# A change to a kernel

A Trainium2 kernel in Tile. Each change is traced through the code before it is run; then its result is given, and at the end why.

## The inputs

From the reference program:

~~~python
D_MODEL = 2048
BATCH = 1
SEQ = 512
DEPTH = 2
CHUNK = 64
Q_BLOCK = 128
ROPE_THETA = 500000.0
NORM_EPS = 1e-6
NEG_INF = -1e30
PLE_DIM = 256
HEAD_DIM = 128
A_HEADS = 6
A_Q_RANK = 384
A_KV_RANK = 256
A_NOPE = 128
A_ROPE = 64
A_V = 128
A_WIDTH = A_HEADS * A_V
B_HEADS = 5
B_WIDTH = B_HEADS * HEAD_DIM
IDX_HEADS = 8
IDX_DIM = 64
TOPK_MAX = 256
C_HEADS = 5
C_QK = 64
C_V = 128
C_WIDTH = C_HEADS * C_V
D_MIX = A_WIDTH + B_WIDTH + C_WIDTH
IN_SPLITS = (A_Q_RANK, A_KV_RANK, A_ROPE, A_WIDTH,
             B_WIDTH, B_WIDTH, B_WIDTH, IDX_HEADS * IDX_DIM, IDX_DIM, IDX_HEADS, B_WIDTH,
             C_HEADS * 2 * C_QK, C_HEADS * 2 * C_QK, C_WIDTH, C_WIDTH)
D_IN = sum(IN_SPLITS)
kernel_name = "hybrid_mla_dsa_diff_streaming_block"
_drawn_inputs = setup_inputs
def setup_inputs(seed: int = 0) -> dict:
    key = jax.random.key(seed)
    ks = jax.random.split(key, 20)
    f32 = jnp.float32
    nrm = lambda k, shape, sc: jax.random.normal(k, shape, f32) * sc
    x = nrm(ks[0], (BATCH, SEQ, D_MODEL), 1.0)
    p = nrm(ks[1], (DEPTH, BATCH, SEQ, PLE_DIM), 1.0)
    start = jax.random.randint(ks[2], (BATCH, 1), 0, 64, dtype=jnp.int32) * CHUNK
    positions = (start + jnp.arange(SEQ, dtype=jnp.int32)[None, :]).astype(jnp.int32)
    return {
        "x": x,
        "p": p,
        "positions": positions,
        "w_in": nrm(ks[3], (DEPTH, D_MODEL, D_IN), D_MODEL ** -0.5),
        "w_uq": nrm(ks[4], (DEPTH, A_Q_RANK, A_HEADS * (A_NOPE + A_ROPE)), A_Q_RANK ** -0.5),
        "w_ukv": nrm(ks[5], (DEPTH, A_KV_RANK, A_HEADS * (A_NOPE + A_V)), A_KV_RANK ** -0.5),
        "w_o": nrm(ks[6], (DEPTH, D_MIX, D_MODEL), D_MIX ** -0.5),
        "norm_g": 1.0 + nrm(ks[7], (DEPTH, D_MODEL), 0.02),
        "q_norm_g": 1.0 + nrm(ks[8], (DEPTH, A_Q_RANK), 0.02),
        "kv_norm_g": 1.0 + nrm(ks[9], (DEPTH, A_KV_RANK), 0.02),
        "lam_q1": nrm(ks[10], (DEPTH, C_QK), 0.1),
        "lam_k1": nrm(ks[11], (DEPTH, C_QK), 0.1),
        "lam_q2": nrm(ks[12], (DEPTH, C_QK), 0.1),
        "lam_k2": nrm(ks[13], (DEPTH, C_QK), 0.1),
        "subln_g": 1.0 + nrm(ks[14], (DEPTH, C_V), 0.02),
        "w_ple": nrm(ks[15], (DEPTH, PLE_DIM, D_MODEL), PLE_DIM ** -0.5),
        "w_pg": nrm(ks[16], (DEPTH, D_MODEL, D_MODEL), D_MODEL ** -0.5),
        "final_g": 1.0 + nrm(ks[17], (D_MODEL,), 0.02),
    }
def setup_inputs(seed=0):
    import zlib
    import numpy as np
    out = dict(_drawn_inputs(seed))
    spreads = {}
    factors = {'norm_g': 3.819,
     'q_norm_g': 8.0,
     'kv_norm_g': 8.0,
     'lam_q1': 3.705,
     'lam_k1': 5.165,
     'subln_g': 8.0,
     'final_g': 7.986,
     'lam_q2': 8.0,
     'lam_k2': 3.418}
    for name, (base, spread) in spreads.items():
        noise = np.random.default_rng([zlib.crc32(name.encode()), seed]).standard_normal(out[name].shape)
        drawn = base * np.exp(spread * noise) if base else spread * noise
        out[name] = __import__('jax').numpy.asarray(drawn.astype(out[name].dtype))
    for name, factor in factors.items():
        out[name] = (out[name] * factor).astype(out[name].dtype)
    return out
~~~

## The kernel

This version passes the check below.

~~~python
import math
from contextlib import ExitStack
import numpy as np
import concourse.bass as bass
import concourse.tile as tile
from concourse import mybir
from concourse.masks import make_identity
from concourse._compat import with_exitstack
F32 = mybir.dt.float32
F32R = mybir.dt.float32r
BF16 = mybir.dt.bfloat16
I32 = mybir.dt.int32
AF = mybir.ActivationFunctionType
ALU = mybir.AluOpType
AX = mybir.AxisListType
PSUM = bass.MemoryType.PSUM
DEPTH, SEQ, D = 2, 512, 2048
KT = D // 128
NB = SEQ // 128
PLE = 256
EPS = 1e-6
NEG = -1e30
TAKEN = -3e38
A_H, B_H, C_H, I_H = 6, 5, 5, 8
SC_A = 192 ** -0.5
SC_B = 128 ** -0.5
SC_C = 64 ** -0.5
LAM_INIT = [0.8 - 0.6 * math.exp(-0.3 * i) for i in range(DEPTH)]
O_CQ, O_CKV, O_KR, O_GA = 0, 384, 640, 704
O_QB = O_GA + 768
O_KB, O_VB = O_QB + 640, O_QB + 1280
O_QI = O_QB + 1920
O_KI = O_QI + 512
O_WI = O_KI + 64
O_GB = O_WI + 8
O_QC = O_GB + 640
O_KC, O_VC, O_GC = O_QC + 640, O_QC + 1280, O_QC + 1920
def rope_order():
    first, freq = [], []
    for r in (0, 2, 1, 3):
        for second in (0, 1):
            for i in range(8):
                freq.append(4 * i + r)
                first.append(1 - second)
    return np.array(freq), np.array(first)
FREQ, FIRST = rope_order()
PERM_A = np.where(FIRST == 1, FREQ, FREQ + 32)
PERM_B = np.concatenate([np.where(FIRST[:32] == 1, FREQ[:32] // 2, FREQ[:32] // 2 + 16), np.arange(32, 128)])
PERM_C = np.concatenate([np.where(FIRST[:16] == 1, FREQ[:16] // 4, FREQ[:16] // 4 + 8), np.arange(16, 64)])
PERM_C2 = np.concatenate([PERM_C, PERM_C + 64])
SWAP = [i ^ 8 for i in range(32)]
def in_tiles():
    t = {}
    for j in range(3):
        t["cq", j] = O_CQ + 128 * j + np.arange(128)
    for j in range(2):
        t["ckv", j] = O_CKV + 128 * j + np.arange(128)
    t["krki", 0] = np.concatenate([O_KR + PERM_A, O_KI + PERM_C])
    for j in range(4):
        t["qi", j] = O_QI + 128 * j + PERM_C2
    for j in range(A_H):
        t["ga", j] = O_GA + 128 * j + np.arange(128)
    for j in range(B_H):
        t["qb", j] = O_QB + 128 * j + PERM_B
        t["kb", j] = O_KB + 128 * j + PERM_B
        t["gb", j] = O_GB + 128 * j + np.arange(128)
    for j in range(C_H):
        t["qc", j] = O_QC + 128 * j + PERM_C2
        t["kc", j] = O_KC + 128 * j + PERM_C2
        t["gc", j] = O_GC + 128 * j + np.arange(128)
    t["vb", 0] = O_VB + np.arange(384)
    t["vb", 1] = np.concatenate([O_VB + 384 + np.arange(256), O_WI + np.arange(8)])
    t["vc", 0] = O_VC + np.arange(384)
    t["vc", 1] = O_VC + 384 + np.arange(256)
    return t
IN_TILES = in_tiles()
IN_GROUPS = [
    [("cq", 0), ("cq", 1), ("cq", 2), ("krki", 0)],
    [("ckv", 0), ("ckv", 1), ("qi", 0), ("qi", 1)],
    [("vb", 1)],
    [("vc", 0)],
    [("vc", 1)],
    [("vb", 0)],
    [("qi", 2), ("qi", 3), ("qc", 0), ("kc", 0)],
    [("qc", 1), ("kc", 1), ("qc", 2), ("kc", 2)],
    [("qc", 3), ("kc", 3), ("qc", 4), ("kc", 4)],
    [("qb", 0), ("kb", 0), ("qb", 1), ("kb", 1)],
    [("qb", 2), ("kb", 2), ("qb", 3), ("kb", 3)],
    [("qb", 4), ("kb", 4), ("ga", 0), ("ga", 1)],
    [("ga", 2), ("ga", 3), ("ga", 4), ("ga", 5)],
    [("gc", 0), ("gc", 1), ("gc", 2), ("gc", 3)],
    [("gc", 4), ("gb", 0), ("gb", 1), ("gb", 2)],
    [("gb", 3), ("gb", 4)],
]
GROUP_COLS = [np.concatenate([IN_TILES[x] for x in g]) for g in IN_GROUPS]
N_SLOTS = 59
N_RAW = 8
N_TMP = 5
SHARE = 0.55
GAP = object()
MIX_ORDER = list(range(0, 6)) + list(range(11, 16)) + list(range(6, 11))
class Stream:
    def __init__(self, shapes):
        self.off, o = [], 0
        for kt, cols in shapes:
            self.off.append((o, kt, cols))
            o += 128 * kt * cols
        self.size = o
S_IN = Stream([(2, len(c)) for c in GROUP_COLS for _ in range(8)])
S_D = Stream([(2, 512) for _ in range(32)])
S_PLE = Stream([(2, 512) for _ in range(4)])
S_UQ = Stream([(kt, 384) for _ in range(3) for kt in (2, 1)])
S_UKV = Stream([(2, n) for _ in range(3) for n in (384, 128)])
CC_NG, CC_QG, CC_KVG, CC_SUB, CC_FIN = 0, 32, 38, 42, 44
N_CC = 60
def host_arrays(inputs):
    a = {k: np.asarray(v) for k, v in inputs.items()}
    def chunks(w, cols):
        k = w.shape[0] // 128
        x = w[:, cols].reshape(k // 2, 2, 128, len(cols))
        return x.transpose(0, 2, 1, 3).reshape(-1)
    w_in = np.stack([np.concatenate([chunks(a["w_in"][i], c) for c in GROUP_COLS]) for i in range(DEPTH)])
    def square(w):
        return np.stack([np.concatenate([chunks(w[i], np.arange(512 * g, 512 * g + 512)) for g in range(4)])
                         for i in range(DEPTH)])
    order = np.concatenate([128 * m + np.arange(128) for m in MIX_ORDER])
    w_o = square(a["w_o"][:, order])
    w_pg = square(a["w_pg"])
    w_ple = square(a["w_ple"])
    uq, ukv = [], []
    for i in range(DEPTH):
        q, kv = [], []
        for j in range(3):
            h = (2 * j, 2 * j + 1)
            cols = np.concatenate([192 * x + np.arange(128) for x in h] + [192 * x + 128 + PERM_A for x in h])
            x = a["w_uq"][i][:, cols].reshape(3, 128, 384)
            q += [x[:2].transpose(1, 0, 2).reshape(-1), x[2].reshape(-1)]
            cols = np.concatenate([256 * h[0] + np.arange(128)] + [256 * x + 128 + np.arange(128) for x in h])
            kv += [chunks(a["w_ukv"][i], cols), chunks(a["w_ukv"][i], 256 * h[1] + np.arange(128))]
        uq.append(np.concatenate(q))
        ukv.append(np.concatenate(kv))
    def col(g):
        return g.reshape(-1, 128).T
    cc = np.concatenate([col(a["norm_g"]), col(a["q_norm_g"]), col(a["kv_norm_g"]), col(a["subln_g"]),
                         col(a["final_g"])], axis=1)
    lam = np.stack([a["lam_q1"], a["lam_k1"], a["lam_q2"], a["lam_k2"]], axis=1).reshape(1, DEPTH * 256)
    base = (500000.0 ** (np.arange(32) / 32.0)).astype(np.float32)
    inv = (np.float32(1.0) / base).astype(np.float32)
    rc = np.zeros((128, 8), np.float32)
    for half in range(2):
        s = slice(64 * half, 64 * half + 64)
        rc[s, 0] = inv[FREQ]
        rc[s, 1] = np.where(FIRST == 1, -1.0, 1.0)
    rc[:32, 2] = 1.0
    for half in range(2):
        rc[64 * half:64 * half + 16, 4] = 1.0
    rc[:, 3] = 1.0 - rc[:, 2]
    rc[:, 5] = 1.0 - rc[:, 4]
    c = np.ascontiguousarray
    return {
        "x": c(a["x"][0].T), "p": c(a["p"][:, 0].transpose(0, 2, 1)), "positions": c(a["positions"]),
        "w_in": w_in, "w_o": w_o, "w_pg": w_pg, "w_ple": w_ple,
        "w_uq": np.stack(uq), "w_ukv": np.stack(ukv), "cc": c(cc), "lam": c(lam), "rc": rc,
    }
@with_exitstack
def trunk(ctx: ExitStack, tc: tile.TileContext, t, out):
    nc = tc.nc
    PE, ACT, DVE, POOL = nc.tensor, nc.scalar, nc.vector, nc.gpsimd
    const = ctx.enter_context(tc.tile_pool(name="const", bufs=1))
    big = ctx.enter_context(tc.tile_pool(name="big", bufs=N_SLOTS))
    dram = ctx.enter_context(tc.tile_pool(name="dram", bufs=1, space=bass.MemoryType.DRAM))
    wts = ctx.enter_context(tc.tile_pool(name="wts", bufs=3))
    work = ctx.enter_context(tc.tile_pool(name="work", bufs=2))
    small = ctx.enter_context(tc.tile_pool(name="small", bufs=8))
    psum = ctx.enter_context(tc.tile_pool(name="psum", bufs=4, space=PSUM))
    def f32(ap):
        return ap.bitcast(F32)
    def slot(dt=F32):
        return big.tile([128, 512], dt, name="g", tag="g")
    def tmp():
        return work.tile([128, 512], F32, name="t", tag="t", bufs=N_TMP)
    def raw_slot(dt=F32):
        return big.tile([128, 512], dt, name="z", tag="z", bufs=N_RAW)
    def fetched():
        return work.tile([128, 512], F32, name="v", tag="v", bufs=2)
    def at():
        return psum.tile([128, 512], F32, name="at", tag="at")
    def pp():
        return psum.tile([128, 512], F32, name="pp", tag="pp")
    def sm(n=1):
        return small.tile([128, 4], F32, name="sm", tag="sm", bufs=16)[:, :n]
    identf = const.tile([128, 128], F32, name="identf")
    make_identity(nc, identf)
    identb = const.tile([128, 128], BF16, name="identb")
    DVE.tensor_copy(identb, identf)
    ones = const.tile([128, 2], F32R, name="ones")
    DVE.tensor_copy(ones, identf[:, 0:1].to_broadcast([128, 2]))
    DVE.tensor_scalar(ones, f32(ones), 0.0, 1.0, op0=ALU.mult, op1=ALU.add)
    maskb = const.tile([128, 64], BF16, name="maskb")
    DVE.memset(maskb, 0.0)
    DVE.memset(maskb[0:64], NEG)
    cc = const.tile([128, N_CC], F32, name="cc")
    nc.sync.dma_start(cc, t["cc"])
    rc = const.tile([128, 8], F32, name="rc")
    nc.sync.dma_start(rc, t["rc"])
    def split_into(hi, lo, src):
        ACT.activation(hi, src, AF.Copy)
        DVE.tensor_tensor(lo, src, f32(hi), op=ALU.subtract)
    TOP, LOW = slice(0, 64), slice(64, 128)
    def stack(y):
        res = []
        for a, b in ((TOP, LOW), (LOW, TOP)):
            o = slot(F32R)
            ACT.activation(o[a], y[a], AF.Copy)
            DVE.tensor_tensor(o[b], y[a], f32(o[a]), op=ALU.subtract)
            res.append(o)
        return res
    def twice(y, half, lo=None):
        a, b = (TOP, LOW) if half == 0 else (LOW, TOP)
        hi = slot(F32R)
        ACT.activation(hi[a], y[a], AF.Copy)
        ACT.activation(hi[b], y[a], AF.Copy)
        both = lo is None
        if both:
            lo = slot(F32R)
        DVE.tensor_tensor(lo[a], y[a], f32(hi[a]), op=ALU.subtract)
        if both:
            DVE.tensor_tensor(lo[b], y[a], f32(hi[a]), op=ALU.subtract)
        return hi, lo
    def split(src):
        hi, lo = slot(F32R), slot(F32R)
        split_into(hi, lo, src)
        return hi, lo
    acc = const.tile([128, 512], F32, name="acc")
    def add_square(src, first):
        if first:
            ACT.activation(acc, src, AF.Square)
        else:
            s = tmp()
            ACT.activation(s, src, AF.Square)
            POOL.tensor_tensor(acc, acc, s, op=ALU.add)
    def col_sums(parts):
        ps = at()
        for b in range(NB):
            for n, s in enumerate(parts):
                PE.matmul(ps[:, 2 * b:2 * b + 2], s[:, 128 * b:128 * b + 128], ones, start=(n == 0), stop=(n == 1))
        return ps[:, 0:2 * NB:2]
    def rsqrt(dst, src, n, size):
        DVE.tensor_scalar(dst[:, :n], src, 1.0 / size, EPS, op0=ALU.mult, op1=ALU.add)
        ACT.activation(dst[:, :n], dst[:, :n], AF.Sqrt)
        DVE.reciprocal(dst[:, :n], dst[:, :n])
    def spread(cols):
        ps = at()
        for b in range(NB):
            PE.transpose(ps[:, 128 * b:128 * b + 128], cols[:, b:b + 1].to_broadcast([128, 128]), identf)
        return ps
    def chunk(name, layer, stream, idx, gcols=None):
        off, kt, cols = stream.off[idx]
        raw = wts.tile([128, 1024], F32, name="wr", tag="wr")[:, :kt * cols]
        src = t[name]
        nc.sync.dma_start(raw, bass.AP(tensor=src.tensor, offset=src.offset + layer * stream.size + off,
                                       ap=[[kt * cols, 128], [1, kt * cols]]))
        res = []
        for k in range(kt):
            r = raw[:, k * cols:(k + 1) * cols]
            hi = wts.tile([128, 512], F32R, name="wh", tag="wh", bufs=4)[:, :cols]
            lo = wts.tile([128, 512], F32R, name="wl", tag="wl", bufs=4)[:, :cols]
            if gcols is None:
                ACT.activation(hi, r, AF.Copy)
                DVE.tensor_tensor(lo, r, f32(hi), op=ALU.subtract)
            else:
                g = gcols[k]
                ACT.activation(hi, r, AF.Copy, scale=g)
                DVE.scalar_tensor_tensor(lo, r, g, f32(hi), op0=ALU.mult, op1=ALU.subtract)
            res.append((hi, lo))
        return res
    def mm3(ps, l, r, start, stop):
        PE.matmul(ps, l[0], r[0], start=start, stop=False)
        PE.matmul(ps, l[0], r[1], start=False, stop=False)
        PE.matmul(ps, l[1], r[0], start=False, stop=stop)
    def mm2(ps, q, qs, hi, lo, n, half, start, stop):
        a = TOP if half == 0 else LOW
        PE.matmul(ps, q[:, qs], hi[:, :n], start=start, stop=False)
        PE.matmul(ps, q[a, qs], lo[a, :n], start=False, stop=stop)
    def mm_us(n):
        return max(0.107, n * 0.000422)
    def cut(x, s):
        return (x[0][:, s], x[1][:, s])
    streams, done = [], set()
    class Side:
        def __init__(self, gen, share):
            self.gen, self.share, self.budget, self.need, self.alive = gen, share, 0.0, None, True
            streams.append(self)
        def step(self):
            if not self.alive or (self.need is not None and self.need not in done):
                return False
            self.need = None
            got = next(self.gen, None)
            if got is None:
                self.alive = False
                return False
            if got is GAP:
                return False
            if isinstance(got, tuple):
                self.need = got
                return True
            self.budget -= got
            return True
    def pump(us):
        for s in streams:
            s.budget = min(s.budget + s.share * us, 4.0)
            while s.budget > 0 and s.step():
                pass
    def finish(key):
        while key not in done:
            for s in list(streams):
                s.step()
    def products(ps, src, us, load, one):
        nm = len(ps)
        for c in range(8):
            w = load(c)
            if c < 7:
                for k in range(2):
                    for m in range(nm):
                        one(m, w[k], src(2 * c + k), c == 0 and k == 0, False)
                    pump(3 * nm * us)
            else:
                for m in range(nm):
                    for k in range(2):
                        one(m, w[k], src(2 * c + k), False, k == 1)
                    if m % 2:
                        pump(12 * us)
            yield c
        yield ps
    def group_t(name, layer, stream, first, nm, src, gcol=None):
        ps = [pp() for _ in range(nm)]
        def load(c):
            g = None if gcol is None else [cc[:, gcol + 2 * c + k:gcol + 2 * c + k + 1] for k in range(2)]
            return chunk(name, layer, stream, first + c, g)
        def one(m, w, x, start, stop):
            mm3(ps[m], cut(w, slice(128 * m, 128 * m + 128)), x, start, stop)
        yield from products(ps, src, 0.216, load, one)
    def group_tok(name, layer, stream, first, n, src, gcol):
        ps = [pp() for _ in range(NB)]
        def load(c):
            return chunk(name, layer, stream, first + c, [cc[:, gcol + 2 * c + k:gcol + 2 * c + k + 1] for k in range(2)])
        def one(b, w, x, start, stop):
            mm3(ps[b][:, :n], cut(x, slice(128 * b, 128 * b + 128)), w, start, stop)
        yield from products(ps, src, mm_us(n), load, one)
    hs = {}
    def input_tile(k):
        while len(hs) < min(k + 4, KT):
            j = len(hs)
            tag = ("e", "th", "tl")[j // 2 % 3]
            raw = work.tile([128, 1280], F32, name="x", tag=tag, bufs=1)
            nc.sync.dma_start(raw[:, :1024].rearrange("p (k n) -> p k n", k=2),
                              t["x"][128 * j:128 * j + 256, :].rearrange("(k p) n -> p k n", k=2))
            for i in range(2):
                hs[j + i] = split(raw[:, 512 * i:512 * i + 512])
            for i in range(2):
                add_square(raw[:, 512 * i:512 * i + 512], j + i == 0)
        return hs[k]
    lam_c = const.tile([128, DEPTH], F32, name="lam_c")
    sub_c = const.tile([128, DEPTH], F32, name="sub_c")
    def lambdas():
        lamv = slot()
        nc.sync.dma_start(lamv, bass.AP(tensor=t["lam"].tensor, offset=t["lam"].offset, ap=[[0, 128], [1, 512]]))
        for i in range(DEPTH):
            d = sm(4)
            junk = slot()
            for j in range(2):
                o = 256 * i + 128 * j
                DVE.scalar_tensor_tensor(junk[:, :64], lamv[:, o:o + 64], 1.0, lamv[:, o + 64:o + 128],
                                         op0=ALU.mult, op1=ALU.mult, accum_out=d[:, j:j + 1])
            ACT.activation(d[:, 2:4], d[:, 0:2], AF.Exp)
            DVE.tensor_tensor(lam_c[:, i:i + 1], d[:, 2:3], d[:, 3:4], op=ALU.subtract)
            DVE.tensor_scalar(lam_c[:, i:i + 1], lam_c[:, i:i + 1], LAM_INIT[i], None, op0=ALU.add)
            DVE.tensor_scalar(sub_c[:, i:i + 1], cc[:, CC_SUB + i:CC_SUB + i + 1], 1.0 - LAM_INIT[i], None,
                              op0=ALU.mult)
    cosA = const.tile([128, 512], F32, name="cosA")
    sinA = const.tile([128, 512], F32, name="sinA")
    def angles():
        posi = work.tile([128, 512], I32, name="posi", tag="e", bufs=1)
        nc.sync.dma_start(posi, bass.AP(tensor=t["positions"].tensor, offset=t["positions"].offset,
                                        ap=[[0, 128], [1, 512]]))
        ang = slot()
        DVE.tensor_copy(ang, posi)
        DVE.tensor_scalar(ang, ang, rc[:, 0:1], None, op0=ALU.mult)
        magic = 1.5 * 2.0 ** 23
        for r, quarter in ((sinA, 0.0), (cosA, 0.25)):
            n = slot()
            DVE.tensor_scalar(n, ang, 1.0 / (2 * math.pi), quarter, op0=ALU.mult, op1=ALU.add)
            DVE.tensor_scalar(n, n, magic, magic, op0=ALU.add, op1=ALU.subtract)
            DVE.scalar_tensor_tensor(r, n, -6.28125, ang, op0=ALU.mult, op1=ALU.add)
            DVE.scalar_tensor_tensor(r, n, -1.93500518798828125e-3, r, op0=ALU.mult, op1=ALU.add)
            DVE.scalar_tensor_tensor(r, n, -3.0199159819567529e-7, r, op0=ALU.mult, op1=ALU.add)
            if quarter:
                DVE.tensor_scalar(r, r, math.pi / 2, None, op0=ALU.add)
            DVE.tensor_scalar(r, r, 3.1415925, -3.1415925, op0=ALU.min, op1=ALU.max)
            ACT.activation(r, r, AF.Sin)
        DVE.tensor_scalar(sinA, sinA, rc[:, 1:2], None, op0=ALU.mult)
    def table(kind, R):
        m = 2 if kind == "b" else 4
        c = work.tile([128, 512], F32, name="cos", tag="cos", bufs=1)
        s = work.tile([128, 512], F32, name="sin", tag="sin", bufs=1)
        DVE.tensor_scalar(c, cosA, rc[:, m:m + 1], rc[:, m + 1:m + 2], op0=ALU.mult, op1=ALU.add)
        DVE.tensor_tensor(c, c, R, op=ALU.mult)
        DVE.scalar_tensor_tensor(s, sinA, rc[:, m:m + 1], R, op0=ALU.mult, op1=ALU.mult)
        return c, s
    def rope(src, cs, rows=slice(0, 128), eng=POOL):
        a, b = tmp(), tmp()
        DVE.stream_shuffle(b[rows], src[rows], SWAP)
        eng.tensor_tensor(a[rows], src[rows], cs[0][rows], op=ALU.mult)
        POOL.tensor_tensor(b[rows], b[rows], cs[1][rows], op=ALU.mult)
        POOL.tensor_tensor(a[rows], a[rows], b[rows], op=ALU.add)
        return a
    BO = [128 * (i * (i + 1) // 2) for i in range(NB)]
    KO = [0, 512, 896, 1152]
    def soft(ps, n, scale, e):
        st = sm(4)
        DVE.tensor_reduce(st[:, 0:1], ps[:, :n], op=ALU.max, axis=AX.X)
        DVE.tensor_scalar(st[:, 1:2], st[:, 0:1], -scale, None, op0=ALU.mult)
        ACT.activation(e, ps[:, :n], AF.Exp, bias=st[:, 1:2], scale=scale, accum_out=st[:, 2:3])
        DVE.reciprocal(st[:, 3:4], st[:, 2:3])
        return st[:, 3:4]
    def causal(ps, i):
        PE.matmul(ps[:, 128 * i + 64:128 * i + 128], identb, maskb, start=False, stop=True)
    def attend(probs, v):
        th = work.tile([128, 1280], F32R, name="th", tag="th", bufs=1)
        tl = work.tile([128, 1280], F32R, name="tl", tag="tl", bufs=1)
        for kb in range(NB):
            n = 128 * (NB - kb)
            ps = at()
            for i in range(kb, NB):
                PE.transpose(ps[:, 128 * (i - kb):128 * (i - kb) + 128],
                             probs[:, BO[i] + 128 * kb:BO[i] + 128 * kb + 128], identf)
            split_into(th[:, KO[kb]:KO[kb] + n], tl[:, KO[kb]:KO[kb] + n], ps[:, :n])
            yield 0.107 * (NB - kb)
        yield GAP
        po = at()
        for kb in range(NB):
            s = slice(KO[kb], KO[kb] + 128 * (NB - kb))
            mm3(po[:, 128 * kb:], v(kb), (th[:, s], tl[:, s]), kb == 0, kb == NB - 1)
        attend.po = po
        yield 1.8
    def new_probs():
        return work.tile([128, 1280], F32, name="e", tag="e", bufs=1)
    h = None
    for L in range(DEPTH):
        done.clear()
        streams.clear()
        ng = CC_NG + 16 * L
        rcol = const.tile([128, 4], F32, name=f"rcol{L}")
        R = work.tile([128, 512], F32, name="R", tag="R", bufs=1)
        tabA = (cosA, sinA)
        tab = {}
        z = {}
        get_h = input_tile if L == 0 else h.__getitem__
        def factors():
            rsqrt(rcol, col_sums(split(acc)), 4, D)
            yield
            ACT.activation(R, spread(rcol), AF.Copy)
            tab["c"] = table("c", R)
            yield
        vdram = {k: dram.tile([128, NB, 640], F32, name=k + "_d", tag=k + "_d") for k in ("vb", "vc")}
        odram = {}
        raw = {}
        keys = {}
        wi = None
        def take(nm):
            nonlocal wi
            kind, j = nm
            if kind in ("vb", "vc"):
                c0, n = (0, 384) if j == 0 else (384, 256)
                for b in range(NB):
                    r = tmp()
                    ACT.activation(r[:, :n], z[nm][b][:, :n], AF.Copy, scale=rcol[:, b:b + 1])
                    nc.gpsimd.dma_start(vdram[kind][:, b, c0:c0 + n], r[:, :n])
                if nm == ("vb", 1):
                    wi = const.tile([128, NB, 8], F32, name=f"wi{L}")
                    for b in range(NB):
                        DVE.tensor_scalar(wi[:, b], z[nm][b][:, 256:264], rcol[:, b:b + 1], None, op0=ALU.mult)
            elif kind in ("ga", "gb", "gc"):
                gate(kind, j)
            else:
                raw[nm] = raw_slot()
                ACT.activation(raw[nm], z[nm], AF.Copy)
            done.add(nm)
        def value_parts(kind, x):
            r = fetched()
            nc.sync.dma_start(r.rearrange("p (b d) -> p b d", b=NB), vdram[kind][:, :, 128 * x:128 * x + 128])
            p = split(r)
            return lambda kb: cut(p, slice(128 * kb, 128 * kb + 128))
        def put_out(m, po):
            o = tmp()
            ACT.activation(o, po, AF.Copy)
            odram[m] = dram.tile([128, 512], F32, name=f"o{m}_d", tag=f"o{m}_d")
            nc.gpsimd.dma_start(odram[m], o)
            done.add(("out", m))
        def latents(kind, n, size, res):
            zs = [raw.pop((kind, j)) for j in range(n)]
            total = slot()
            for j in range(n):
                DVE.tensor_tensor(zs[j], zs[j], R, op=ALU.mult)
                s = tmp() if j else total
                ACT.activation(s, zs[j], AF.Square)
                if j:
                    POOL.tensor_tensor(total, total, s, op=ALU.add)
            yield GAP
            parts = split(total)
            yield GAP
            r = sm(4)
            rsqrt(r, col_sums(parts), 4, size)
            yield 0.9
            yield GAP
            rb = spread(r)
            for j in range(n):
                DVE.tensor_tensor(zs[j], zs[j], rb, op=ALU.mult)
                res.append(split(zs[j]))
            yield 0.5
        def shared_keys():
            y = raw.pop(("krki", 0))
            DVE.tensor_tensor(y[TOP], y[TOP], R[TOP], op=ALU.mult)
            y1 = rope(y, tabA, TOP)
            keys["r"] = twice(y1, 0)
            yield GAP
            y2 = rope(y, tab["c"], LOW)
            keys["i"] = twice(y2, 1)
            done.add(("keys", 0))
        def mla():
            cq, ckv = [], []
            yield ("cq", 2)
            yield from latents("cq", 3, 384, cq)
            yield ("krki", 0)
            yield from shared_keys()
            yield ("ckv", 1)
            yield from latents("ckv", 2, 256, ckv)
            yield GAP
            kr = keys["r"]
            for j in range(3):
                g = [cc[:, CC_QG + 3 * L + k:CC_QG + 3 * L + k + 1] for k in range(3)]
                w = chunk("w_uq", L, S_UQ, 2 * j, g[:2]) + chunk("w_uq", L, S_UQ, 2 * j + 1, g[2:])
                q = []
                for m in range(3):
                    ps = at()
                    for k in range(3):
                        mm3(ps, cut(w[k], slice(128 * m, 128 * m + 128)), cq[k], k == 0, k == 2)
                    q.append(split(ps) if m < 2 else stack(rope(ps, tabA, eng=DVE)))
                    yield 1.95
                g = [cc[:, CC_KVG + 2 * L + k:CC_KVG + 2 * L + k + 1] for k in range(2)]
                def nope_key(w):
                    ps = at()
                    for k in range(2):
                        mm3(ps, cut(w[k], slice(0, 128)), ckv[k], k == 0, k == 1)
                    return split(ps)
                w = chunk("w_ukv", L, S_UKV, 2 * j, g)
                kn = nope_key(w)
                yield 1.3
                vp = []
                for b2 in range(2):
                    ps = at()
                    for b in range(2):
                        bs = slice(128 * (2 * b2 + b), 128 * (2 * b2 + b) + 128)
                        for k in range(2):
                            mm3(ps[:, 256 * b:256 * b + 256], cut(ckv[k], bs), cut(w[k], slice(128, 384)),
                                k == 0, k == 1)
                    vp.append(split(ps))
                    yield 1.3
                for x in range(2):
                    if x:
                        kn = nope_key(chunk("w_ukv", L, S_UKV, 2 * j + 1, g))
                        yield 1.3
                    yield GAP
                    probs = new_probs()
                    for i in range(NB):
                        n = 128 * (i + 1)
                        ps = at()
                        qs = slice(128 * i, 128 * i + 128)
                        mm3(ps[:, :n], cut(q[x], qs), cut(kn, slice(0, n)), True, False)
                        mm2(ps[:, :n], q[2][x], qs, kr[0], kr[1], n, x, False, False)
                        causal(ps, i)
                        e = probs[:, BO[i]:BO[i] + n]
                        r = soft(ps, n, SC_A, e)
                        DVE.tensor_scalar(e, e, r, None, op0=ALU.mult)
                        yield 5 * mm_us(n)
                    yield GAP
                    def v(kb, x=x):
                        o = 256 * (kb % 2) + 128 * x
                        return cut(vp[kb // 2], slice(o, o + 128))
                    yield from attend(probs, v)
                    put_out(2 * j + x, attend.po)
        bias, score = {}, {}
        def indexer():
            yield ("vb", 1)
            yield ("keys", 0)
            ki = keys["i"]
            for x in range(I_H):
                if x % 2 == 0:
                    yield ("qi", x // 2)
                    q = stack(rope(raw.pop(("qi", x // 2)), tab["c"]))
                    yield GAP
                for i in range(1, NB):
                    n = 128 * (i + 1)
                    ps = at()
                    qs = slice(128 * i, 128 * i + 128)
                    mm2(ps[:, :n], q[x % 2], qs, ki[0], ki[1], n, x % 2, True, True)
                    rl = tmp()
                    ACT.activation(rl[:, :n], ps[:, :n], AF.Relu)
                    if x == 0:
                        score[i] = slot()
                        DVE.tensor_scalar(score[i][:, :n], rl[:, :n], wi[:, i, x:x + 1], None, op0=ALU.mult)
                    else:
                        DVE.scalar_tensor_tensor(score[i][:, :n], rl[:, :n], wi[:, i, x:x + 1], score[i][:, :n],
                                                 op0=ALU.mult, op1=ALU.add)
                    yield 2 * mm_us(n)
            done.add(("score", 0))
        def choose():
            yield ("score", 0)
            for i in range(1, NB):
                DVE.memset(score[i][0:64, 128 * i + 64:128 * i + 128], NEG)
            for _ in range(16):
                for i in range(1, NB):
                    n = 128 * (i + 1)
                    top = small.tile([128, 8], F32, name="top", tag="top", bufs=4)
                    DVE.max(top, score[i][:, :n])
                    DVE.match_replace(score[i][:, :n], top, score[i][:, :n], TAKEN)
                yield 2.7
            allowed = work.tile([128, 1152], BF16, name="bias", tag="bias", bufs=1)
            for i in range(1, NB):
                n = 128 * (i + 1)
                bias[i] = allowed[:, BO[i] - 128:BO[i] - 128 + n]
                DVE.tensor_scalar(bias[i][:, :n], score[i][:, :n], 0.5 * TAKEN, NEG, op0=ALU.is_gt, op1=ALU.mult)
            done.add(("bias", 0))
        csum = const.tile([128, 4 * C_H], F32, name=f"csum{L}")
        def diff_needs(x):
            return [("kc", x), ("vc", 0 if x < 3 else 1)]
        def diff_ready(x):
            q = stack(rope(raw.pop(("qc", x)), tab["c"]))
            y = rope(raw.pop(("kc", x)), tab["c"])
            kl = slot(F32R)
            return q, [twice(y, c, kl)[0] for c in range(2)], kl, value_parts("vc", x)
        def diff_probs(x, ops, probs):
            q, k, kl, _ = ops
            for i in range(NB):
                n = 128 * (i + 1)
                qs = slice(128 * i, 128 * i + 128)
                e = probs[:, BO[i]:BO[i] + n]
                e2 = tmp()[:, :n]
                rr = []
                for c in range(2):
                    ps = at()
                    mm2(ps[:, :n], q[c], qs, k[c], kl, n, c, True, False)
                    causal(ps, i)
                    rr.append(soft(ps, n, SC_C, (e, e2)[c]))
                DVE.tensor_scalar(e2, e2, rr[1], lam_c[:, L:L + 1], op0=ALU.mult, op1=ALU.mult)
                DVE.scalar_tensor_tensor(e, e, rr[0], e2, op0=ALU.mult, op1=ALU.subtract)
                yield 4 * mm_us(n)
        def diff_end(x, po):
            s = tmp()
            ACT.activation(s, po, AF.Square)
            parts = split(s)
            put_out(11 + x, po)
            return parts
        def diff_after(x, parts):
            DVE.tensor_copy(csum[:, 4 * x:4 * x + 4], col_sums(parts))
            if x == C_H - 1:
                rsqrt(csum, csum, 4 * C_H, 128)
                done.add(("csum", 0))
        def dsa_needs(x):
            return [("bias", 0), ("kb", x), ("vb", 0 if x < 3 else 1)]
        def dsa_ready(x):
            if x == 0:
                tab["b"] = table("b", R)
            q = split(rope(raw.pop(("qb", x)), tab["b"]))
            k = split(rope(raw.pop(("kb", x)), tab["b"]))
            return q, k, None, value_parts("vb", x)
        def dsa_probs(x, ops, probs):
            q, k = ops[:2]
            for i in range(NB):
                n = 128 * (i + 1)
                qs = slice(128 * i, 128 * i + 128)
                ps = at()
                mm3(ps[:, :n], cut(q, qs), cut(k, slice(0, n)), True, False)
                if i == 0:
                    causal(ps, i)
                else:
                    PE.matmul(ps[:, :n], identb, bias[i][:, :n], start=False, stop=True)
                e = probs[:, BO[i]:BO[i] + n]
                r = soft(ps, n, SC_B, e)
                DVE.tensor_scalar(e, e, r, None, op0=ALU.mult)
                yield 3 * mm_us(n) + n * 0.000422
        def dsa_end(x, po):
            put_out(6 + x, po)
        def heads():
            c = (diff_needs, diff_ready, diff_probs, diff_end, diff_after)
            b = (dsa_needs, dsa_ready, dsa_probs, dsa_end, lambda x, r: None)
            todo = [(c, x) for x in range(C_H)] + [(b, x) for x in range(B_H)]
            ops, after = None, None
            for n, (f, x) in enumerate(todo):
                if ops is None:
                    for key in f[0](x):
                        yield key
                    ops = f[1](x)
                    for _ in range(3):
                        yield GAP
                probs = new_probs()
                yield from f[2](x, ops, probs)
                if after is not None:
                    after()
                    yield 0.9
                yield GAP
                here, ops = ops, None
                yield from attend(probs, here[3])
                po = attend.po
                parts = f[3](x, po)
                after = lambda f=f, x=x, parts=parts: f[4](x, parts)
                if n + 1 < len(todo):
                    g, y = todo[n + 1]
                    if all(key in done for key in g[0](y)):
                        ops = g[1](y)
                yield GAP
            after()
        def mixers():
            yield from mla()
            yield from indexer()
            yield from heads()
        mixed = {}
        def gate(kind, x):
            m = {"ga": 0, "gb": 6, "gc": 11}[kind] + x
            s = tmp()
            DVE.tensor_tensor(s, z[kind, x], R, op=ALU.mult)
            ACT.activation(s, s, AF.Silu)
            finish(("out", m))
            o = fetched()
            nc.sync.dma_start(o, odram[m])
            if kind == "gc":
                finish(("csum", 0))
                rb = spread(csum[:, 4 * x:4 * x + 4])
                DVE.tensor_tensor(o, o, rb, op=ALU.mult)
                DVE.scalar_tensor_tensor(o, o, sub_c[:, L:L + 1], s, op0=ALU.mult, op1=ALU.mult)
            else:
                POOL.tensor_tensor(o, o, s, op=ALU.mult)
            hi, lo = (raw_slot if m in (9, 10) else slot)(F32R), (raw_slot if m in (8, 9, 10) else slot)(F32R)
            split_into(hi, lo, o)
            mixed[m] = (hi, lo)
        fac = factors()
        Side(mixers(), SHARE)
        Side(choose(), 0.7)
        for gi, names in enumerate(IN_GROUPS):
            if names[0][0] in ("vb", "vc"):
                gen = group_tok("w_in", L, S_IN, 8 * gi, len(IN_TILES[names[0]]), get_h, ng)
            else:
                gen = group_t("w_in", L, S_IN, 8 * gi, len(names), get_h, ng)
            for got in gen:
                if gi == 0 and L == 0 and got == 2:
                    angles()
                if gi == 0 and L == 0 and got == 4:
                    lambdas()
                if gi == 0 and got in (5, 6):
                    next(fac)
            if names[0][0] in ("vb", "vc"):
                z[names[0]] = got
            else:
                z.update(zip(names, got))
            for nm in names:
                take(nm)
        if L == 0:
            h = [hs[k] for k in range(KT)]
        mix = [mixed[m] for m in MIX_ORDER]
        pl = [work.tile([128, 1280], F32R, name="th", tag="th", bufs=1),
              work.tile([128, 1280], F32R, name="tl", tag="tl", bufs=1)]
        def embedding(g):
            if g == 0:
                for k in range(2):
                    r = tmp()
                    nc.sync.dma_start(r, t["p"][L, 128 * k:128 * k + 128, :])
                    split_into(pl[0][:, 512 * k:512 * k + 512], pl[1][:, 512 * k:512 * k + 512], r)
            w = chunk("w_ple", L, S_PLE, g)
            res = []
            for m in range(4):
                ps = at()
                for k in range(2):
                    s = slice(512 * k, 512 * k + 512)
                    mm3(ps, cut(w[k], slice(128 * m, 128 * m + 128)), (pl[0][:, s], pl[1][:, s]), k == 0, k == 1)
                res.append(ps)
            return res
        for g in range(4):
            for ps in group_t("w_o", L, S_D, 8 * g, 4, mix.__getitem__):
                if g == 3 and ps == 4:
                    ple = embedding(0)
            for m in range(4):
                k = 4 * g + m
                r = tmp()
                POOL.tensor_tensor(r, f32(h[k][0]), f32(h[k][1]), op=ALU.add)
                DVE.tensor_tensor(r, ps[m], r, op=ALU.add)
                split_into(h[k][0], h[k][1], r)
        mixed = mix = None
        new = []
        for g in range(4):
            for ps in group_t("w_pg", L, S_D, 8 * g, 4, h.__getitem__):
                if g and ps == 1:
                    ple = embedding(g)
            for m in range(4):
                k = 4 * g + m
                last = L == DEPTH - 1
                s, r = tmp(), slot() if last else tmp()
                ACT.activation(s, ps[m], AF.Sigmoid)
                DVE.tensor_tensor(s, s, ple[m], op=ALU.mult)
                POOL.tensor_tensor(r, f32(h[k][0]), f32(h[k][1]), op=ALU.add)
                DVE.tensor_tensor(r, r, s, op=ALU.add)
                add_square(r, k == 0)
                new.append(r if last else split(r))
        h = new
    rcol = const.tile([128, 4], F32, name="rcolF")
    rsqrt(rcol, col_sums(split(acc)), 4, D)
    R = work.tile([128, 512], F32, name="R", tag="R", bufs=1)
    ACT.activation(R, spread(rcol), AF.Copy)
    for k in range(KT):
        DVE.scalar_tensor_tensor(h[k], h[k], cc[:, CC_FIN + k:CC_FIN + k + 1], R, op0=ALU.mult, op1=ALU.mult)
        nc.sync.dma_start(out[128 * k:128 * k + 128, :], h[k])
def kernel(**inputs):
    import concourse.bacc as _bacc
    from concourse.bass_utils import run_bass_kernel_spmd as _run
    nc = _bacc.Bacc("TRN2", target_bir_lowering=False, num_devices=1)
    arrays, aps = {}, {}
    for name, a in host_arrays(inputs).items():
        arrays[f"in_{name}_dram"] = a
        aps[name] = nc.dram_tensor(f"in_{name}_dram", a.shape, mybir.dt.from_np(a.dtype), kind="ExternalInput").ap()
    out = nc.dram_tensor("out_0_dram", (D, SEQ), F32, kind="ExternalOutput").ap()
    with tile.TileContext(nc, schedule_with_timeline_sim=True) as tc:
        trunk(tc, aps, out)
    r = _run(nc, [arrays], core_ids=[0])
    return np.ascontiguousarray(r.results[0]["out_0_dram"].T).reshape(1, SEQ, D)
~~~

## The check

Each version is built for the chip and then run in the instruction-level simulator with its race detector on. The run must end, and the outputs must be finite and agree with the reference within bounds. A version can fail by a data race, a semaphore race, a deadlock, NaN or inf, wrong values, a read of memory that it has not written, or a refusal by the build. The simulator fills memory that was never written with NaN and refuses most reads of bytes that still belong to an earlier tile. Tile gives a tile its slot at its first write; tiles of one tag take their slots in the order in which the code first writes them, while other ready work may be reordered; a deadlock over slots is found when the kernel is built.

## Change 1, to the kernel above

~~~diff
--- before.py
+++ after.py
@@ -82,12 +82,12 @@
     [("vc", 1)],
     [("vb", 0)],
     [("qi", 2), ("qi", 3), ("qc", 0), ("kc", 0)],
-    [("qc", 1), ("kc", 1), ("qc", 2), ("kc", 2)],
-    [("qc", 3), ("kc", 3), ("qc", 4), ("kc", 4)],
+    [("ga", 0), ("ga", 1), ("qc", 1), ("kc", 1)],
+    [("qc", 2), ("kc", 2), ("qc", 3), ("kc", 3)],
+    [("ga", 2), ("ga", 3), ("qc", 4), ("kc", 4)],
     [("qb", 0), ("kb", 0), ("qb", 1), ("kb", 1)],
-    [("qb", 2), ("kb", 2), ("qb", 3), ("kb", 3)],
-    [("qb", 4), ("kb", 4), ("ga", 0), ("ga", 1)],
-    [("ga", 2), ("ga", 3), ("ga", 4), ("ga", 5)],
+    [("ga", 4), ("ga", 5), ("qb", 2), ("kb", 2)],
+    [("qb", 3), ("kb", 3), ("qb", 4), ("kb", 4)],
     [("gc", 0), ("gc", 1), ("gc", 2), ("gc", 3)],
     [("gc", 4), ("gb", 0), ("gb", 1), ("gb", 2)],
     [("gb", 3), ("gb", 4)],
@@ -96,7 +96,7 @@
 N_SLOTS = 59
 N_RAW = 8
 N_TMP = 5
-SHARE = 0.55
+SHARE, SHARE_HEADS = 0.55, 0.25
 GAP = object()
 MIX_ORDER = list(range(0, 6)) + list(range(11, 16)) + list(range(6, 11))
 class Stream:
@@ -723,29 +723,37 @@
         def mixers():
             yield from mla()
             yield from indexer()
+            main.share = SHARE_HEADS
             yield from heads()
-        mixed = {}
+        gated = {}
         def gate(kind, x):
             m = {"ga": 0, "gb": 6, "gc": 11}[kind] + x
             s = tmp()
             DVE.tensor_tensor(s, z[kind, x], R, op=ALU.mult)
             ACT.activation(s, s, AF.Silu)
             finish(("out", m))
-            o = fetched()
-            nc.sync.dma_start(o, odram[m])
+            r = fetched()
+            nc.sync.dma_start(r, odram[m])
+            o = slot()
             if kind == "gc":
                 finish(("csum", 0))
-                rb = spread(csum[:, 4 * x:4 * x + 4])
-                DVE.tensor_tensor(o, o, rb, op=ALU.mult)
+                DVE.tensor_tensor(o, r, spread(csum[:, 4 * x:4 * x + 4]), op=ALU.mult)
                 DVE.scalar_tensor_tensor(o, o, sub_c[:, L:L + 1], s, op0=ALU.mult, op1=ALU.mult)
             else:
-                POOL.tensor_tensor(o, o, s, op=ALU.mult)
-            hi, lo = (raw_slot if m in (9, 10) else slot)(F32R), (raw_slot if m in (8, 9, 10) else slot)(F32R)
-            split_into(hi, lo, o)
-            mixed[m] = (hi, lo)
+                POOL.tensor_tensor(o, r, s, op=ALU.mult)
+            gated[m] = o
+        mixed = []
+        def mix(k):
+            while len(mixed) < min(k + 5, KT):
+                j = len(mixed)
+                f = raw_slot if j < 2 else slot
+                hi, lo = f(F32R), f(F32R)
+                split_into(hi, lo, gated.pop(MIX_ORDER[j]))
+                mixed.append((hi, lo))
+            return mixed[k]
         fac = factors()
-        Side(mixers(), SHARE)
-        Side(choose(), 0.7)
+        main = Side(mixers(), SHARE)
+        Side(choose(), 0.37)
         for gi, names in enumerate(IN_GROUPS):
             if names[0][0] in ("vb", "vc"):
                 gen = group_tok("w_in", L, S_IN, 8 * gi, len(IN_TILES[names[0]]), get_h, ng)
@@ -766,7 +774,6 @@
                 take(nm)
         if L == 0:
             h = [hs[k] for k in range(KT)]
-        mix = [mixed[m] for m in MIX_ORDER]
         pl = [work.tile([128, 1280], F32R, name="th", tag="th", bufs=1),
               work.tile([128, 1280], F32R, name="tl", tag="tl", bufs=1)]
         def embedding(g):
@@ -785,7 +792,7 @@
                 res.append(ps)
             return res
         for g in range(4):
-            for ps in group_t("w_o", L, S_D, 8 * g, 4, mix.__getitem__):
+            for ps in group_t("w_o", L, S_D, 8 * g, 4, mix):
                 if g == 3 and ps == 4:
                     ple = embedding(0)
             for m in range(4):
@@ -794,7 +801,7 @@
                 POOL.tensor_tensor(r, f32(h[k][0]), f32(h[k][1]), op=ALU.add)
                 DVE.tensor_tensor(r, ps[m], r, op=ALU.add)
                 split_into(h[k][0], h[k][1], r)
-        mixed = mix = None
+        mixed = None
         new = []
         for g in range(4):
             for ps in group_t("w_pg", L, S_D, 8 * g, 4, h.__getitem__):
~~~

### Trace

1. The diff, hunk by hunk.
 - IN_GROUPS: the ga tiles move earlier and mix with qc, kc, qb, kb. It touches the `pp` banks, tag "z" (8 slots) and the order of `take`.
 - `SHARE_HEADS`: a constant, used as the main stream's share after the indexer.
 - `gate`: fetches into `r` (tag "v"), writes a new `o = slot()` (tag "g", 59 slots), and stores it in `gated[m]`. The hi/lo split leaves `gate`.
 - `mix(k)`: splits lazily, up to four tiles ahead of `k`; `raw_slot` if `j < 2`, else `slot`.
 - `main = Side(...)`, and choose's share becomes 0.37.
 - `group_t("w_o", ...)` takes `mix` as its source; the list `mix` is gone.
 - `mixed = None` replaces `mixed = mix = None`.

2. Group order: does every tile still appear once, with matching widths? ga 0 to 5 sit in groups 7, 7, 9, 9, 11, 11; qc/kc 1 to 4 in 7, 8, 8, 9; qb/kb 0 to 4 in 10, 10, 11, 12, 12. Each of these groups has four tiles of 128 columns, so `S_IN` and `host_arrays` follow, both being built from `GROUP_COLS`. This closes.

3. Can `finish(("out", m))` for an early ga loop for ever while emitting? Group 7 takes ga 0 after groups 0 and 1 have put cq, krki and ckv into `done`. `mla` yields only the keys `("cq", 2)`, `("krki", 0)`, `("ckv", 1)`. It therefore reaches every `put_out(2 * j + x, ...)`, and ga 0 to 5 need no more. For gc, heads need kc, vc, then `("bias", 0)`, kb and vb, all in groups before 13; csum comes in the first dsa head. This closes.

4. Names: `main` is read inside the generator `mixers`, whose body first runs at a pump, after `main = Side(...)`. `mix` closes over `mixed` and `gated`, and `mixed = None` runs after the last w_o group. The closures hold.

5. Operands of `gate`: `POOL.tensor_tensor(o, r, s, ...)` has all operands in SBUF. For gc, `DVE.tensor_tensor(o, r, spread(...), ...)` has one PSUM input, and the Trainium skill's PSUM page allows VectorE at most one. `r` is written by the DMA from `odram[m]`, which `put_out` writes before adding the `done` key. All bytes have a writer.

6. Tag "z": do raw tiles exceed 8? Group 8 adds qc2, kc2, qc3, kc3. The main stream receives about 41.5 × 0.25 ≈ 10 us per group and a diff head costs about 6 us, so pairs are popped as they come. choose costs 16 × 2.7 = 43.2 us and receives about 15 us per group from group 7, ending about group 10, so qb0 can go before qb3, kb3, qb4, kb4 arrive. The estimate stays at or under 8; no fault is established here.

7. Tag "g" during the gates: h occupies 16 × 2 = 32 slots, in layer 0 through `hs[j + i] = split(...)` and in layer 1 through `new.append(... split(r))`. Gated outputs grow to 16, one slot each, making 48. A dsa head needs 2 + 2 + 2 = 6, so about 54 while the last heads run. A diff head needs 7 plus 2 for its `parts` while only the six ga outputs and, until `choose` has ended, the three `score` tiles stand. This fits in 59.

8. Tag "g" in the w_o stage: what must be alive together? `group_t` is run four times with `mix`, and each run reads all 16 pairs through `src(2 * c + k)`. So no pair of group 0 is released before group 3 has read it.

 h is needed as well: the lines after each group read `f32(h[k][0])`, `f32(h[k][1])` and then `split_into(h[k][0], h[k][1], r)` in place, and w_pg reads all of h later. No h slot is released in this stage.

9. Count of the pairs. `f = raw_slot if j < 2 else slot` gives j = 0, 1 four tiles of tag "z". j = 2 to 15 give 14 × 2 = 28 tiles of tag "g". With h that is 32 + 28 = 60, against `N_SLOTS = 59`. For comparison, the old line put hi of m = 9, 10 and lo of m = 8, 9, 10 into "z": five tiles, leaving 27, and 32 + 27 = 59 exactly. The counts agree with the constant there, and the new condition is at least one slot short.

10. The loop by hand, "g" slots in use.
 - Start: 32 + 16 gated = 48.
 - After j = 0, 1: the sources `gated.pop(...)` are released, 46.
 - j = 2: 46 + 2 = 48, then the source goes, 47. Each further trip adds one net slot.
 - After j = 8: 53. After j = 13: 58, which is 32 + 24 + 2 remaining gated tiles.
 - j = 14: hi takes slot 59. lo needs a 60th. The source is released only after `DVE.tensor_tensor(lo, src, f32(hi), ...)`, which is the very write that needs the slot.

11. Could reordered work free a slot? Group 0's matmuls for c = 7 read pair 14, so its four `pp` banks never finish, and "pp" has 4 buffers, so group 1 cannot begin. Pairs 2 to 13 wait for groups 1 to 3; h waits for group 0's result; the gated tile of j = 15 waits for its own hi and lo, later in the tag's order. Remaining head temporaries only add to the demand, and their release does not lower the count below 59. Even if the sources vanished early, step 9's 60 stands. Nothing frees a slot.

12. Could the three or four idle "z" slots help? `slot()` names tag "g" and `raw_slot()` names tag "z", each with its own `bufs`; without `offset=`, Tile shares slots by tag only. The idle slots are out of reach.

13. Forecast: the reordered groups, the new operands and the closures hold. The w_o stage of layer 0 demands 60 tiles in a 59-slot tag with a closed cycle of releases, on every schedule, so it comes ahead of any doubt from step 6. The slot deadlock should be found at the build.

Verdict before the run: it deadlocks (chance of passing: 3 in 100).

### Result

The version deadlocked.

~~~text
DeadlockException: Deadlock detected!
Tile cos_16016 (needed by I-16018, InstTensorScalarPtr from kernel.py::406) is waiting for a slot of tag 'cos' (without tag= or offset=, a tile's tag is its name) of pool 'work' (bufs=1); all of that tag's slots are held by cos_10749.
Tile t_8403 (needed by I-8404, InstTensorTensor from kernel.py::801) is waiting for a slot of tag 't' (without tag= or offset=, a tile's tag is its name) of pool 'work' (bufs=5); all of that tag's slots are held by t_8102, t_8107, t_8112, t_8117, t_8398.
Tile g_8003 (needed by I-8005, InstTensorTensor from kernel.py::208) is waiting for a slot of tag 'g' (without tag= or offset=, a tile's tag is its name) of pool 'big' (bufs=59); all of that tag's slots are held by g_118, g_119, g_122, g_123, g_132, g_133, g_136, g_137, g_160, g_161, g_164, g_165, g_210, g_211, g_214, g_215, g_260, g_261, g_264, g_265, g_333, g_334, g_337, g_338, g_383, g_384, g_387, g_388, g_451, g_452, g_455, g_456, g_7751, g_7758, g_7784, g_7785, g_7788, g_7789, g_7792, g_7793, g_7808, g_7809, g_7834, g_7835, g_7850, g_7851, g_7876, g_7877, g_7892, g_7893, g_7918, g_7919, g [cut]
Tile wh_8162 (needed by I-8164, InstActivation from kernel.py::269) is waiting for a slot of tag 'wh' (without tag= or offset=, a tile's tag is its name) of pool 'wts' (bufs=4); all of that tag's slots are held by wh_8070, wh_8074, wh_8128, wh_8132.
Tile pp_8122 (needed by I-8136, InstMatmult from kernel.py::278) is waiting for a slot of tag 'pp' (without tag= or offset=, a tile's tag is its name) of pool 'psum' (bufs=4); all of that tag's slots are held by pp_7762, pp_7763, pp_7764, pp_7765.
Tile wr_8262 (needed by I-8263, InstDMACopy from kernel.py::261) is waiting for a slot of tag 'wr' (without tag= or offset=, a tile's tag is its name) of pool 'wts' (bufs=3); all of that tag's slots are held by wr_8160, wr_8194, wr_8228.
If the tiles on a line above must be live at the same time, raise bufs= for their tag or give some of them another tag.
[cut]
~~~

## Trying a fix

Steps 8 to 11 found it: `g_8003`, waiting for tag 'g' (bufs=59), fits lo of j = 14. The printed holders open with 32 h tiles, then `g_7751` and `g_7758`, likely two gated tiles; the list is cut. The threshold `j < 2` sets it off, and more pairs must move to tag "z".

~~~diff
--- before.py
+++ after.py
@@ -747,5 +747,5 @@
             while len(mixed) < min(k + 5, KT):
                 j = len(mixed)
-                f = raw_slot if j < 2 else slot
+                f = raw_slot if j < 4 else slot
                 hi, lo = f(F32R), f(F32R)
                 split_into(hi, lo, gated.pop(MIX_ORDER[j]))
~~~

Four pairs fill the eight "z" slots; the other twelve need 24 "g" slots, so 32 + 24 = 56. The peak, at j = 15 with its source still held, is 32 + 22 + 1 + 2 = 57. The new risk is that "z" is full, but every raw tile has been popped before w_o, and layer 1 can wait for the pairs to be released. The remaining doubt is a hidden fault in layer 1 or in values, and it is small. Chance of passing: 88 in 100.

The patched version passed the check.

The run confirms that `j < 4` removes the slot deadlock and that the outputs agree; the patched version was not run on a chip. It cures the fault and keeps the whole change. It gives up the spare room in "z": four pairs fill all eight slots, so the pairs of j = 2 and 3 may have to wait for the last raw tiles of the layer to be read. Layer 1's raw tiles do not wait longer for the pairs, since they are computed from an h that needs the last w_o group, which has read every pair. Nothing in the run tests `SHARE_HEADS` or the reordered groups alone.

## Why change 1 failed

The rule that decides the case comes from the code and the message: without `offset=`, tiles share only their own tag's `bufs` slots, so tiles of tag "g" that must live together have to fit in `N_SLOTS`. Before the change five tiles of the pairs went to "z", which left 27 in "g" beside h's 32, exactly 59. The condition on j dropped that fifth tile.

On a chip. The build stops while the instructions are being ordered, so no program exists and nothing reaches a chip.

The trace in hindsight. Step 9 decided it and step 10 named the waiting tile, the lo of j = 14. Step 11's closed cycle shows in the four held "pp" banks.

Step 7 left a gap: it counts the heads but not mla, whose cq, ckv, keys, q, kn and vp together reach 26 slots beside h's 32. The patched version has the same lines and built, which settles that for its schedule, as it does step 6's estimate for "z". Neither was a second fault.

To carry over. When a change makes splits lazy or moves them between tags, count for each tag every tile that must live until the last loop that rereads it, add the sources still waiting, and compare with `bufs` exactly, since one slot short is enough to deadlock the build.
